# A change to a kernel

A Trainium2 kernel in raw Bass. Each change is traced through the code before it is run; then its result is given, and at the end why.

## The inputs

From the reference program:

~~~python
D_MODEL = 1024
BATCH = 1
SEQ = 256
DEPTH = 2
N_META = 16
HEAD_DIM = 64
N_Q_HEADS = 8
N_KV_HEADS = 2
GROUP = N_Q_HEADS // N_KV_HEADS
ATTN_WIDTH = N_Q_HEADS * HEAD_DIM
KV_WIDTH = N_KV_HEADS * HEAD_DIM
WINDOW = 128
BLOCK = 128
CONV_CH = D_MODEL // 2
CONV_WIDTH = 31
N_BUCKETS = 32
MAX_DISTANCE = 128
D_FF = 2816
N_EXPERTS = 8
TOP_K = 2
D_EXPERT = 1408
N_DENSE = (DEPTH + 1) // 2
N_MOE = DEPTH // 2
ALPHA = (2 * DEPTH) ** 0.25
BETA = (8 * DEPTH) ** -0.25
LN_EPS = 1e-5
Q_END = ATTN_WIDTH
K_END = Q_END + KV_WIDTH
V_END = K_END + KV_WIDTH
GLU_END = V_END + 2 * CONV_CH
GA_END = GLU_END + D_MODEL
GC_END = GA_END + D_MODEL
IN_WIDTH = GC_END
GRID_W = 64
CTX_LEN = 256
N_MIXERS = 2
N_HEADS = 16
HEAD_DIM_2 = D_MODEL // N_HEADS
NA_KH = 8
NA_KW = 16
NA_QCB = NA_KW
NA_KCB = 2 * NA_KW
WA_KV_HEADS = 4
WA_GROUPS = N_HEADS // WA_KV_HEADS
WA_WINDOW = 128
WA_BLOCK = 128
FFN_RES = 0.5
ROPE_BASE = 10000.0
N_MOD = 9
ALPHA_2 = (2 * DEPTH) ** 0.25
NEG_INF = -1e30
def setup_inputs(seed=0):
    out = dict(first_inputs(seed))
    for name, value in second_inputs(seed + 1).items():
        if name != "x":
            out[name + "_2"] = value
    return out
def setup_inputs(seed=0):
    import zlib
    import numpy as np
    out = dict(_drawn_inputs(seed))
    spreads = {}
    factors = {'conv_b': 4.659,
     'conv_ln_g': 14.112,
     'conv_ln_b': 26.286,
     'sinks': 23.664,
     'ctx_2': 121.39,
     'b_mod_2': 7.934,
     'na_rpb_2': 64.0,
     'wa_sinks_2': 143.894,
     'rel_bias': 2.817,
     'c_ctx_2': 3.21}
    for name, (base, spread) in spreads.items():
        noise = np.random.default_rng([zlib.crc32(name.encode()), seed]).standard_normal(out[name].shape)
        drawn = base * np.exp(spread * noise) if base else spread * noise
        out[name] = __import__('jax').numpy.asarray(drawn.astype(out[name].dtype))
    for name, factor in factors.items():
        out[name] = (out[name] * factor).astype(out[name].dtype)
    return out
~~~

## The kernel

This version passes the check below. Parts that the changes do not touch are left out, as marked.

~~~python
import math
from contextlib import ExitStack, nullcontext
import numpy as np
import concourse.bass as bass
import concourse.mybir as mybir
F32 = mybir.dt.float32
F32R = mybir.dt.float32r
U32 = mybir.dt.uint32
ACT = mybir.ActivationFunctionType
ALU = mybir.AluOpType
AX_X = mybir.AxisListType.X
P = 128
D = 1024
KC = D // P
NMETA, SEQ, CTX = 16, 256, 256
L1 = NMETA + SEQ
T2 = SEQ + CTX
# ... lines 18 to 21 left out
HD = 64
SCALE = HD ** -0.5
D_EXP = 1408
KH = D_EXP // P
# ... lines 26 to 29 left out
TAPS = 31
# ... lines 31 to 36 stand in the diff
RAW_SLOTS = 4
# ... lines 38 to 41 left out
U_ROW, U_AT = 320, 48
# ... lines 43 to 49 left out
MOD_STEPS = 2 * 9 * D // 256
MOD_EXPERTS = 6
MOD_PER_EXPERT = MOD_STEPS // MOD_EXPERTS
BW = 400
RPB_R, RPB_C = 15, 31
RPB_LEN = 16 * RPB_R * RPB_C
C_ID, C_PERM, C_COS, C_SIN = 0, 128, 256, 512
C_NAM, C_WAM, C_IOTA, C_END = 768, 832, 1344, 1352
# ... lines 58 to 64 left out
V_BM = V_DW + 2 * KCV * TAPS
# ... lines 66 to 101 left out
    def __init__(self, name, prev, kinds, cols, steps=None):
        self.name, self.prev, self.next, self.kinds, self.cols, self.steps = name, prev, None, kinds, cols, steps
        self.n = len(kinds)
        self.first = self.a0 = self.d0 = 0
        if prev is not None:
            prev.next = self
            self.first, self.a0, self.d0 = prev.first + prev.n, prev.evacs("a"), prev.evacs("d")
        self.p0, self.pieces = self.piece(0, 0), PIECES * self.n
# ... lines 110 to 121 left out
    def evacs(self, kind, s=None):
        d = self.kinds[:s].count("d")
        return self.d0 + d if kind == "d" else self.a0 + len(self.kinds[:s]) - d
# ... lines 125 to 157 left out
    ph = {}
    prev = None
    def add(name, kinds, cols=None, steps=None):
# ... lines 161 to 174 left out
    add_steps("naqkv", "a", linear_steps(eight * 2 + list(range(8, 12)), [LAT] * 8 + [CTXT] * 8 + [BOTH] * 4))
# ... lines 176 to 178 left out
    add_steps("waqkv", "a", linear_steps(list(range(6)) + [4, 5], [LAT] * 6 + [CTXT] * 2))
# ... lines 180 to 184 left out
    def __init__(self, ph, name, half, source, host, first, var, rstd, make):
        self.name, self.half, self.source, self.host, self.first = name, half, ph[source], ph[host], first
        self.q = self.ORDER.index((name, half))
        self.c0 = (LAT, CTXT)[half][0]
        self.t = slice(half * SEQ, half * SEQ + SEQ)
        self.mean, self.centre, self.var, self.rstd, self.make = 0, {0: (0, KC)}, var, rstd, make
        self.squares = {0: (0, 4), 1: (4, KC)}
        self.layer, self.idx = {"b1": (0, 0), "2a0": (0, 3), "2n0": (0, 6), "2b0": (1, 0), "2a1": (1, 3)}[name]
        self.table = ["2a0", "2n0", "2b0", "2a1", "b1"].index(name)
        self.gcol = {"2a0": V_B, "2n0": V_B + 16, "2b0": V_B + 32, "2a1": V_B + 48, "b1": V_LN2 + 16}[name]
    def base(self, c=0):
# ... lines 196 to 208 left out
    last = {n: ph[n].n - KH - KC for n in ("fa0", "fb0", "fa1")}
# ... lines 210 to 215 left out
    def __init__(self, sem):
        self.sem, self.n, self.off = sem, 0, 0
    def inc(self, ins, by=1):
        self.n += by
        ins.then_inc(self.sem, by)
        return ins
    @property
    def value(self):
        return self.n + self.off
def build(nc, ins, out):
    ph = plan()
# ... lines 227 to 232 left out
    ctx = ExitStack()
    with ctx:
        def sb(name, shape, dt=F32, where=None):
            return (where or ctx).enter_context(nc.sbuf_tensor(name, shape, dt))
        def sem(name):
            return ctx.enter_context(nc.semaphore(name))
# ... lines 239 to 245 left out
        UH2, UL2 = [t[:, U_AT:U_AT + KC * T2].rearrange("p (k t) -> p k t", k=KC) for t in (UHF, ULF)]
        TMP = sb("TMP", [P, 4, T2])
# ... lines 248 to 250 left out
        CST = sb("CST", [P, C_END])
        VEC = sb("VEC", [P, V_END])
        MOD = sb("MOD", [P, 2, MOD_STEPS, 2])
# ... lines 254 to 260 left out
        SK2 = sb("SK2", [P, 16])
        NSK1 = sb("NSK1", [P, 2, 8])
        NSK2 = sb("NSK2", [P, 16])
        NM = sb("NM", [P, 8])
        NMX = sb("NMX", [P, 8])
        DEN = sb("DEN", [P, 8])
        ESK = sb("ESK", [P, 8])
        RDEN = sb("RDEN", [P, 8])
# ... lines 269 to 275 left out
        FREE = sb("FREE", [P, 16])
        AB = sb("AB", [P, 5, 2, 2, KC])
# ... lines 278 to 285 left out
        MTILE = [MRAW[:, :], TMP[:, :, :].rearrange("p a b -> p (a b)")]
        SIL, HT = SILHT[:, 0:2, :], SILHT[:, 2:4, :]
# ... lines 288 to 298 stand in the diff
            CONV = sb("CONV", [P, KCV, L1], where=region)
            KZ = sb("KZ", [P, 2, L1], where=region)
# ... lines 301 to 307 left out
            with ExitStack() as sub:
                Q1 = sb("Q1", [P, 5, L1], where=sub)
                B1 = [sb(f"B1_{q}", [P, 8, n], where=sub) for q, n in enumerate((NMETA, NMETA + P, L1))]
# ... lines 311 to 317 stand in the diff
        mod_rows = nc.dram_tensor("mod_rows", (4, 2, MOD_STEPS, 256), F32, kind="Internal").ap()
        na_bias = nc.dram_tensor("na_bias", (8, 2, 64, 2, 2, SEQ), F32, kind="Internal").ap()
        IDENT = CST[:, C_ID:C_ID + P]
# ... lines 321 to 327 left out
        s_pc = sem("s_pc")
# ... lines 329 to 334 left out
        s_eva = sem("s_eva")
        s_evd = sem("s_evd")
        s_ms = sem("s_ms")
        s_uh = sem("s_uh")
        s_ul = sem("s_ul")
# ... lines 340 to 351 left out
        s_dve = sem("s_dve")
        s_sc = sem("s_sc")
        s_sb = sem("s_sb")
        s_ex = sem("s_ex")
        s_tp = sem("s_tp")
        s_pt = sem("s_pt")
        s_pv = sem("s_pv")
        s_o = sem("s_o")
        s_rd = sem("s_rd")
        s_ot = sem("s_ot")
# ... lines 362 to 368 stand in the diff
        s_nb = sem("s_nb")
# ... lines 370 to 387 left out
        s_rsw = sem("s_rsw")
        s_rope = sem("s_rope")
# ... lines 390 to 403 left out
        U_BEFORE = ["win0", "ffn", "win1", "moe", "fa0", "fa0.1", "naqkv", "naqkv.1", "fb0", "fb0.1", "fa1", "fa1.1",
                    "waqkv", "waqkv.1", "fb1"]
        U_IDX = {n: k for k, n in enumerate(U_BEFORE)}
# ... lines 407 to 413 left out
        LN_BASE, base = {}, 0
# ... lines 415 to 420 left out
        SIL_BASE, base = {}, 0
# ... lines 422 to 424 left out
        HID_BASE, base = {}, 0
# ... lines 426 to 430 left out
        atts = {}
        unit = kvn = its = 0
        for name, nq, groups, inner, values in (
                ("b0", 3, 1, 4, 1), ("b1", 2, 1, 4, 1), ("na", 4, 1, 8, 8), ("wa", 2, 2, 4, 2)):
            a = atts[name] = Att()
# ... lines 436 to 442 stand in the diff
                a.layer = int(name[1])
                a.qts = [(0, NMETA), (NMETA, P), (NMETA + P, P)][-nq:]
                a.keys = [(0, NMETA), (0, NMETA + P), (0, L1)][-nq:]
                a.vt = [(0, NMETA), (NMETA, P), (NMETA + P, P)]
            else:
                a.layer = 0 if name == "na" else 1
# ... lines 449 to 464 stand in the diff
            a.hi = a.qts[-1][0] + a.qts[-1][1]
# ... lines 466 to 469 left out
        def slot_piece(p, t):
            x = PIECES * GATES_FROM + t + PIECE_SLOTS - 1
# ... lines 472 to 482 stand in the diff
            own = ([1, 0] if r == 0 else [2]) if len(a.qts) == 3 else [r]
            units = []
            for x, qt in enumerate(own):
                k0, nk = a.keys[qt]
                at = (0, 0) if x == 0 else (SEQ, 3 * P)
# ... lines 488 to 505 stand in the diff
            t = layer * 72 + idx * KC + c
# ... lines 507 to 537 left out
        def _(sp):
# ... lines 539 to 576 left out
            for i in range(DEPTH):
# ... lines 578 to 583 left out
                else:
                    for s, (_, _, k, _) in enumerate(ph["wo0"].steps[:RAW_SLOTS]):
                        load(ph["wo0"], s, ins["w_o"][0][k])
# ... lines 587 to 598 stand in the diff
                            load(ph["wo0"], s, ins["w_o"][0][k])
# ... lines 600 to 602 left out
            sp.wait_ge(s_ln, LN_BASE["2b1"] + KC)
# ... lines 604 to 606 left out
        def _(pool):
# ... lines 608 to 610 left out
            pool.memset(FREE[:, 0:1], 0.0).then_inc(s_mpc, 2)
            pool.memset(FREE[:, 1:2], 0.0).then_inc(s_mev, 2)
# ... lines 613 to 619 stand in the diff
                for qr in range(4):
                    for h in range(16):
                        src = bass.AP(tensor=rpb_rows.tensor,
                                      offset=h * RPB_R * RPB_C + (7 - qr) * RPB_C + 15,
                                      ap=[[RPB_LEN - 1, 64], [RPB_C, 4], [1, 64]])
                        dst = na_bias[h // 2, qr % 2, :, qr // 2, h % 2, :].rearrange("q (r k) -> q r k", r=4)
                        pool.dma_start(dst, src).then_inc(s_nas, 16)
            def bias_row_copies(layer):
                if layer == 0:
                    pool.wait_ge(s_brow, 4)
# ... lines 630 to 640 stand in the diff
                pool.memset(HPAD[:, :, 0:TAPS - 1], 0.0).then_inc(s_ms, 1)
                pool.wait_ge(s_ms, 4 + i)
                for half in range(2):
                    other = 1 - half
                    pool.memset(KZ[other * HD:other * HD + HD, half, :], 0.0).then_inc(s_zero, 1)
# ... lines 646 to 718 left out
            for c in range(KC):
                if c >= 4:
                    pool.wait_ge(s_ul, KC * U_IDX["fa0"] + c - 3)
                pool.tensor_scalar(TMP[:, c % 4, 0:CTX], H[:, c, L1:TALL], mod(0, 1, c, 1), mod(0, 0, c, 1),
                                   ALU.mult, ALU.add).then_inc(s_um, 1)
            for c in range(KC):
                x = H[:, c, L1:TALL]
                pool.tensor_scalar(x, x, ALPHA, None, ALU.mult).then_inc(s_hnew, 1)
            pool.wait_ge(s_ul, KC * (U_IDX["fa0"] + 1))
# ... lines 728 to 763 stand in the diff
            def piece_product(p, s, h, groups, arrives=None):
# ... lines 765 to 769 left out
                for g, x in order:
                    ps, terms, opens, closes = groups[g]
                    if arrives and g == 0:
                        pe.wait_ge(arrives[0], arrives[1][x])
                    col, mh, ml = terms[x]
# ... lines 775 to 849 left out
            def half_sum(hn, j):
# ... lines 851 to 853 left out
                if j == hn.var:
                    pe.wait_ge(s_s2p, (KC - 1) * (hn.q + 1))
                    pe.matmul(PS[7][:, 0:SEQ], ONES[:, :], TMP[:, 1, hn.t], start=True, stop=True).then_inc(s_hv, 1)
            def turned_pairs(r0, r1):
# ... lines 858 to 865 stand in the diff
                seen = []
                for s, (t, e, k, (c0, n)) in enumerate(p.steps):
# ... lines 868 to 917 left out
            def first_attention(i):
                a, p = atts[f"b{i}"], ph[f"win{i}"]
                def values():
                    pe.wait_ge(s_eva, p.evacs("a", GATES_FROM))
                    pe.wait_ge(s_evd, p.evacs("d", GATES_FROM))
                    pe.wait_ge(s_zero, 4 * (i + 1))
                    for j, (c, nt) in enumerate(a.vt):
                        last = pe.transpose(PS[6][0:nt, j * P:(j + 1) * P], Q1[:, 4, c:c + nt], IDENT)
                    last.then_inc(s_vt, 1)
                def scores(t):
                    if t >= 2:
                        pe.wait_ge(s_ex, a.unit0 + t - 1)
                    for _, it, half, qt, nk, _, at, _ in slot_units(a, t):
                        q0, nq = a.qts[qt]
                        last = pe.matmul(PS[4 + t % 2][0:nq, at:at + nk], Q1[:, it, q0:q0 + nq], KZ[:, half, 0:nk],
                                         start=True, stop=True)
                    last.then_inc(s_sc, 1)
# ... lines 935 to 947 left out
                def times_values(t):
# ... lines 949 to 953 left out
                    for y, (_, _, half, qt, _, tiles, _, to) in enumerate(units):
                        q0, nq = a.qts[qt]
                        for x, j in enumerate(tiles):
                            nt = a.vt[j][1]
# ... lines 958 to 962 left out
                def slot(t):
# ... lines 964 to 969 left out
                    if 0 <= t - 3 < SLOTS:
                        times_values(t - 3)
# ... lines 972 to 1040 stand in the diff
            pe.matmul(PS[6][0:8, 0:BW], RB[:, :], OHT[:, 0:BW], start=True, stop=True).then_inc(s_brow, 1)
# ... lines 1042 to 1073 left out
            in_steps("naqkv")
# ... lines 1075 to 1080 left out
            in_steps("waqkv")
# ... lines 1082 to 1090 left out
        def _(act):
# ... lines 1092 to 1243 left out
            def first_attention(i):
                a = atts[f"b{i}"]
                def values():
                    act.wait_ge(s_vt, a.kv0 + 1)
                    for half in range(2):
                        d = slice(half * HD, half * HD + HD)
                        act.activation(VZ[0:NMETA, half, d], PS[6][0:NMETA, d], ACT.Copy)
                        last = act.activation(VZ[:, half, P:3 * P].rearrange("p (j d) -> p j d", d=P)[:, :, d],
                                              PS[6][:, P:3 * P].rearrange("p (j d) -> p j d", d=P)[:, :, d], ACT.Copy)
                    last.then_inc(s_vs, 1)
                def exps(t):
                    act.wait_ge(s_sb, a.unit0 + t + 1)
                    for b, it, half, qt, nk, _, at, _ in slot_units(a, t):
                        nq = a.qts[qt][1]
                        act.activation(SB1[0:nq, t % 4, at:at + nk], PS[4 + t % 2][0:nq, at:at + nk], ACT.Exp,
                                       bias=NM[0:nq, b:b + 1], accum_out=DEN[0:nq, b:b + 1])
                        last = act.activation(ESK[0:nq, b:b + 1], SK1[0:nq, a.layer, 2 * it + half:2 * it + half + 1], ACT.Exp,
                                              bias=NM[0:nq, b:b + 1])
                    last.then_inc(s_ex, 1)
# ... lines 1263 to 1269 left out
                def copy_turned(t):
                    act.wait_ge(s_tp, a.unit0 + t + 1)
                    for _, _, _, qt, _, tiles, _, to in slot_units(a, t):
                        nq = a.qts[qt][1]
                        last = act.activation(PT1[0:NMETA, t % 2, to:to + nq], PS[6][0:NMETA, to:to + nq], ACT.Copy)
                        if len(tiles) > 1:
                            last = act.activation(PT1[:, t % 2, P:len(tiles) * P], PS[6][:, P:len(tiles) * P], ACT.Copy)
                    last.then_inc(s_pt, 1)
                def slot(t):
# ... lines 1279 to 1286 left out
                    if t >= 6 and t % 4 == 2:
                        it = (t - 6) // 4
                        act.wait_ge(s_pv, a.unit0 + 4 * (it + 1))
                        act.activation(AO[:, it, a.lo:a.hi], PS[7][:, a.lo:a.hi], ACT.Copy).then_inc(s_ao, 1)
# ... lines 1291 to 1354 stand in the diff
            act.wait_ge(s_vec, 16)
            norm("emb", H, H, V_EMB, 0, L1, u=plain_u("win0", 0, L1, "emb"))
            act.wait_ge(s_brow, 2)
            act.activation(BROW[:, 0:BW], PS[6][0:8, 0:BW], ACT.Copy).then_inc(s_brow, 1)
# ... lines 1359 to 1388 left out
                def rounded_out(it0, it1):
                    for it in range(it0, it1):
                        act.wait_ge(s_ao, 4 * i + it + 1)
                        act.activation(UH1[:, it, c0:c0 + n], AO[:, it, c0:c0 + n], ACT.Copy).then_inc(s_ath, 1)
# ... lines 1393 to 1433 left out
            in_steps("naqkv", qkv_copies("naqkv"))
# ... lines 1435 to 1438 left out
            in_steps("waqkv", qkv_copies("waqkv"))
# ... lines 1440 to 1447 left out
        def _(dve):
            own = Tally(s_dve)
# ... lines 1450 to 1466 stand in the diff
                dve.wait_ge(s_hi, p.piece(s, h) + 1)
                dve.tensor_tensor(WL[slot][:, 0:hi - lo], RAW[:, p.raw(s), lo:hi],
                                  WH[slot][:, 0:hi - lo].bitcast(F32), ALU.subtract).then_inc(s_lo, 1)
            def ahead(p, s, pieces=range(PIECES)):
                later = p.step_ahead(s)
# ... lines 1472 to 1643 left out
            def first_attention(i):
# ... lines 1645 to 1654 left out
                def biased(t):
                    dve.wait_ge(s_sc, a.unit0 + t + 1)
                    units = slot_units(a, t)
                    for _, it, half, qt, nk, _, at, _ in units:
                        nq = a.qts[qt][1]
                        ps = PS[4 + t % 2][0:nq, at:at + nk]
# ... lines 1661 to 1670 left out
                    last.then_inc(s_sb, 1)
                return normalised, biased
            def rotated(r0, r1):
# ... lines 1674 to 1743 stand in the diff
# ... lines 1744 to 1880 left out
    both = np.stack([g, u], 2).reshape(e, KC, P, 2, KH, P)
# ... lines 1882 to 1956 left out
~~~

## The check

Each version is built for the chip and then run in the instruction-level simulator with its race detector on. The run must end, and the outputs must be finite and agree with the reference within bounds. A version can fail by a data race, a semaphore race, a deadlock, NaN or inf, wrong values, a read of memory that it has not written, or a refusal by the build. The simulator fills memory that was never written with NaN and refuses most reads of bytes that still belong to an earlier tile. The race detector takes semaphore waits and drains, with what follows from them, as order. Queue order serves between TensorE's matmuls and transposes, except in the row-tile case below; on another engine it does not order a compute instruction's write after an earlier compute instruction's read, whatever the distance. It also counts as data races, when nothing orders them, two engines on one PSUM bank and 32-partition quadrant, reads included; two matmuls from different row tiles of one tiling mode into one bank and quadrant; and two Pool instructions in which different Q7 cores both read or both write the same 16 partitions, the cores being counted from each operand's start partition. A wait on an engine's compute instruction covers its earlier compute instructions. Most reads of SBUF or PSUM bytes last written under another tensor's name are refused, padding included.

## Change 1, to the kernel above

~~~diff
--- before.py
+++ after.py
@@ -31,6 +31,7 @@
 GATES_FROM = 7
 ROPE = [8, 9, 0, 1, 2, 3, 4, 5, 6, 7]
 ROPE_STEPS = {5: (0, 2), 6: (2, 4), 7: (4, 6)}
+ROPE_EARLY = 6
 SLOTS = 16
 NBUCK = 32
 NEG = -1e30
@@ -288,11 +289,9 @@
         CBB = [t[:, :].rearrange("p (t e c) -> p t e c", t=2, e=2) for t in (STD, RSTD)]
         with ExitStack() as region:
             QKV = sb("QKV", [P, 24, T2], where=region)
-            NB = sb("NB", [P, 2, 2, SEQ], where=region)
-            QS2 = sb("QS2", [P, 2, T2], where=region)
             SB2 = sb("SB2", [P, 4, T2], where=region)
-            PT2 = sb("PT2", [P, 2, T2], where=region)
-            OS2 = sb("OS2", [P, 4, P], where=region)
+            PT2 = sb("PT2", [P, 4, T2], where=region)
+            OS2 = sb("OS2", [P, 2, 4, P], where=region)
         with ExitStack() as region:
             SG = sb("SG", [P, 16, L1], where=region)
             HPAD = sb("HPAD", [P, KCV, TAPS - 1 + L1], where=region)
@@ -311,7 +310,8 @@
             with ExitStack() as sub:
                 MIXH = sb("MIXH", [P, KC, U_ROW], F32R, sub)
                 MIXL = sb("MIXL", [P, KC, U_ROW], F32R, sub)
-        PS = [ctx.enter_context(nc.psum_tensor(f"PS{b}", [P, 512], F32)) for b in range(8)]
+        PSA = ctx.enter_context(nc.psum_tensor("PS", [P, 8, 512], F32))
+        PS = [PSA[:, b, :] for b in range(8)]
         bias_row = nc.dram_tensor("bias_row", (8, 1, 2 * BW), F32, kind="Internal").ap()
         bias_rows = nc.dram_tensor("bias_rows", (8, P, 2 * BW), F32, kind="Internal").ap()
         rpb_rows = nc.dram_tensor("rpb_rows", (64, RPB_LEN), F32, kind="Internal").ap()
@@ -362,7 +362,6 @@
         s_ath = sem("s_ath")
         s_atl = sem("s_atl")
         s_zero = sem("s_zero")
-        s_stq = sem("s_stq")
         s_vt = sem("s_vt")
         s_vs = sem("s_vs")
         s_nbd = [sem(f"s_nbd{h}") for h in range(2)]
@@ -436,7 +435,7 @@
             a.name, a.groups, a.inner, a.values = name, groups, inner, values
             a.units = 2 * nq
             a.unit0, a.it0, a.kv0 = unit, its, kvn
-            unit += SLOTS if name[0] == "b" else a.units * groups * inner
+            unit += SLOTS if name[0] == "b" else nq * groups * inner
             its += groups * inner
             kvn += values
             if name[0] == "b":
@@ -449,16 +448,11 @@
                 a.qts = [(0, P), (P, P), (2 * P, P), (3 * P, P)][:nq]
                 a.keys = [(0, T2), (0, T2), (SEQ, CTX), (SEQ, CTX)][:nq]
                 a.vt = [(j * P, P) for j in range(4)]
-                a.qs, a.sbf, a.pt, a.os = QS2, SB2, PT2, OS2
                 first_v = 16 if name == "na" else 10
-                a.vsrc = a.vdst = [QKV[:, first_v + v, :] for v in range(values)]
-                if name == "na":
-                    a.keysof = lambda it, grp, c0, n: QKV[:, bass.ds(8 + it, 1), c0:c0 + n].rearrange("p a t -> p (a t)")
-                    a.valuesof = lambda it, grp, nt, col: QKV[0:nt, bass.ds(16 + it, 1), col:col + HD]\
-                        .rearrange("p a t -> p (a t)")
-                else:
-                    a.keysof = lambda it, grp, c0, n: QKV[:, 8 + grp, c0:c0 + n]
-                    a.valuesof = lambda it, grp, nt, col: QKV[0:nt, 10 + grp, col:col + HD]
+                a.vsrc = [QKV[:, first_v + v, :] for v in range(values)]
+                a.chunk = (lambda it: it) if name == "na" else (lambda it: it // 4)
+                a.key0, a.value0 = 8, first_v
+                a.total = nq * groups * inner
                 a.uh, a.ul = UH2, UL2
             a.sink = name != "na"
             a.lo = a.qts[0][0]
@@ -472,11 +466,9 @@
             return (p, *divmod(x, PIECES)) if x < p.pieces else (p.next, *divmod(x - p.pieces, PIECES))
         def multiplied(eng, p, s):
             eng.wait_ge(s_pc, p.piece(s, PIECES - 1) + 1)
-        def unit_of(a, u):
-            half, qt = divmod(u, len(a.qts))
+        def seen_by(a, qt):
             k0, nk = a.keys[qt]
-            tiles = [j for j, (c, n) in enumerate(a.vt) if c >= k0 and c + n <= k0 + nk]
-            return half, qt, k0, nk, tiles
+            return k0, nk, [j for j, (c, n) in enumerate(a.vt) if c >= k0 and c + n <= k0 + nk]
         def slot_units(a, t):
             it, r = divmod(t, 4)
             half, r = divmod(r, 2)
@@ -488,18 +480,14 @@
                 tiles = [j for j, (c, n) in enumerate(a.vt) if c + n <= nk]
                 units.append((2 * (t % 4) + x, it, half, qt, nk, tiles) + at)
             return units
-        def freed(a, it, u, ring):
-            base = a.unit0 + it * a.units
-            if u >= ring:
-                return base + u - ring + 1
-            return base - a.units + max(v for v in range(a.units) if v % ring == u) + 1
-        def later_unit(a, it, u, more):
-            if u < a.units:
-                return it, u
-            return (it + 1, u - a.units) if more else None
-        def reach(eng, sm, value):
-            if not (isinstance(value, int) and value <= 0):
-                eng.wait_ge(sm, value)
+        def value_at(a, v):
+            return len(a.qts) * (v - 2) + 3
+        def out_at(a, it):
+            return len(a.qts) * (it + 1) + 1
+        def turned_bank(r):
+            return PS[1 + 2 * (r % 2)][:, 0:SEQ] if r < ROPE_EARLY else PS[7][:, SEQ:T2]
+        def window_bias_of(it):
+            return TMP[:, 2 * (it % 2):2 * (it % 2) + 2, :]
         def vec(col, n=1):
             return VEC[:, col:col + n]
         def mod(layer, idx, c, s):
@@ -587,12 +575,12 @@
                 if i == 0:
                     a = atts["na"]
                     sp.wait_ge(s_nas, 16 * 64)
-                    sp.wait_ge(s_pc, ph["naqkv"].p0)
-                    with sp.Fori(0, a.inner) as it:
-                        for half in range(2):
-                            sp.wait_ge(s_sb, a.unit0 + it * a.units - a.units + half * len(a.qts) + 2)
-                            sp.dma_start(NB[:, :, half, :], na_bias[it][:, :, :, half, :].rearrange("r q a k -> (r q) a k"))\
-                                .then_inc(s_nbd[half], 16)
+                    sp.wait_ge(s_ul, KC * (U_IDX["naqkv.1"] + 1))
+                    for it in range(a.inner):
+                        if it >= 2:
+                            sp.wait_ge(s_sb, a.unit0 + len(a.qts) * (it - 2) + 2)
+                        sp.dma_start(window_bias_of(it), na_bias[it].rearrange("r q a h k -> (r q) a (h k)"))\
+                            .then_inc(s_nbd[it % 2], 16)
                 if i == 0:
                     for s, (_, _, k, _) in enumerate(ph["wo0"].steps):
                         if s >= RAW_SLOTS:
@@ -613,7 +601,6 @@
             pool.memset(FREE[:, 2:3], 0.0).then_inc(s_mr[0], 16)
             pool.memset(FREE[:, 3:4], 0.0).then_inc(s_mr[1], 16)
             pool.memset(FREE[:, 4:5], 0.0).then_inc(s_ot, 8)
-            pool.memset(FREE[:, 5:6], 0.0).then_inc(s_stq, 16)
             def window_bias():
                 pool.dma_start(rpb_rows, ins["na_rpb"].to_broadcast([64, RPB_LEN])).then_inc(s_rpb, 16)
                 pool.wait_ge(s_rpb, 16)
@@ -630,11 +617,6 @@
                     pool.dma_start(bias_row.rearrange("h a w -> h (a w)"), BROW[:, :]).then_inc(s_browd, 16)
                     pool.wait_ge(s_browd, 16)
                     pool.dma_start(bias_rows, bias_row.to_broadcast([8, P, 2 * BW])).then_inc(s_browd, 16)
-            def stage_queries(a, it, half, src, c0, n):
-                reach(pool, s_sc, a.unit0 + it * a.units - (0 if half else a.units // 2))
-                r = slice(HD * half, HD * half + HD)
-                pool.tensor_copy(a.qs[r, half, 0:n], src[r, bass.ds(it, 1), c0:c0 + n]
-                                 .rearrange("p a t -> p (a t)")).then_inc(s_stq, 1)
             for i in range(DEPTH):
                 if i == 1:
                     pool.wait_ge(s_pc, ph["win1"].p0)
@@ -728,36 +710,13 @@
             two_halves("b1")
             two_halves("2a0")
             a = atts["na"]
-            pool.wait_ge(s_evd, ph["naqkv"].d0)
-            pool.wait_ge(s_stq, 2 * a.it0)
-            pool.memset(QS2[:, :, :], 0.0).then_inc(s_zero, 1)
-            pool.wait_ge(s_eva, ph["naqkv"].evacs("a"))
-            pool.wait_ge(s_zero, 9)
-            with pool.Fori(0, a.inner) as it:
-                for half in range(2):
-                    pool.wait_ge(s_nbd[half], (it + 1) * 16)
-                    pool.wait_ge(s_stq, 2 * (a.it0 + it) + half)
-                    mask = CST[:, C_NAM:C_NAM + 64].rearrange("p (a k) -> p a k", a=1).to_broadcast([P, 4, 64])
-                    for qt in range(2):
-                        nbv = NB[:, qt, half, :].rearrange("p (r k) -> p r k", r=4)
-                        last = pool.tensor_tensor(nbv, nbv, mask, ALU.add)
-                    last.then_inc(s_nb, 1)
-                    pool.wait_ge(s_nb, 2 * it + half + 1)
-                    stage_queries(a, it, half, QKV, 0, T2)
-            pool.wait_ge(s_stq, 2 * atts["wa"].it0)
+            mask = CST[:, C_NAM:C_NAM + 64].rearrange("p (a k) -> p a k", a=1).to_broadcast([P, 16, 64])
+            for it in range(a.inner):
+                pool.wait_ge(s_nbd[it % 2], 16 * (it // 2 + 1))
+                nbv = window_bias_of(it).rearrange("p a (r k) -> p (a r) k", k=64)
+                pool.tensor_tensor(nbv, nbv, mask, ALU.add).then_inc(s_nb, 1)
             for name in ("2n0", "2b0", "2a1"):
                 two_halves(name)
-            a = atts["wa"]
-            pool.wait_ge(s_evd, ph["waqkv"].d0)
-            pool.wait_ge(s_stq, 2 * a.it0)
-            pool.memset(QS2[:, :, :], 0.0).then_inc(s_zero, 1)
-            pool.wait_ge(s_zero, 10)
-            for grp in range(a.groups):
-                pool.wait_ge(s_rope, (6, 10)[grp])
-                with pool.Fori(0, a.inner) as i:
-                    for half in range(2):
-                        stage_queries(a, i + grp * a.inner, half, QKV, 0, SEQ)
-            pool.wait_ge(s_stq, 2 * (a.it0 + a.groups * a.inner))
             modulate("fb1", "2n1", 1, 6, SEQ)
         @block.tensor
         def _(pe):
@@ -858,8 +817,8 @@
                 for r in range(r0, r1):
                     pe.wait_ge(s_eva, ph["waqkv"].evacs("a", ROPE[r] // 2 + 1))
                     if r >= 2:
-                        pe.wait_ge(s_rope, r - 1)
-                    pe.matmul(PS[1 + 2 * (r % 2)][:, 0:SEQ], CST[:, C_PERM:C_PERM + P], QKV[:, ROPE[r], 0:SEQ],
+                        pe.wait_ge(s_rope, r - 1 if r < ROPE_EARLY else r)
+                    pe.matmul(turned_bank(r), CST[:, C_PERM:C_PERM + P], QKV[:, ROPE[r], 0:SEQ],
                               start=True, stop=True).then_inc(s_rsw, 1)
             def in_steps(name):
                 p = ph[name]
@@ -972,69 +931,82 @@
                 return slot
             def attention(name):
                 a = atts[name]
-                def values():
-                    for v, src in enumerate(a.vsrc):
-                        if v >= 2:
-                            pe.wait_ge(s_vs, a.kv0 + v - 1)
-                        for j, (c, nt) in enumerate(a.vt):
-                            last = pe.transpose(PS[3 + v % 2][0:nt, j * P:(j + 1) * P], src[:, c:c + nt], IDENT)
-                        last.then_inc(s_vt, 1)
-                def scores(it, u, grp):
-                    half, qt, k0, nk, _ = unit_of(a, u)
-                    q0, nq = a.qts[qt]
-                    if qt == 0:
-                        pe.wait_ge(s_stq, 2 * (a.it0 + it) + half + 1)
-                    reach(pe, s_ex, freed(a, it, u, 3))
-                    pe.matmul(PS[u % 3][0:nq, 0:nk], a.qs[:, half, q0:q0 + nq], a.keysof(it, grp, k0, nk),
-                              start=True, stop=True).then_inc(s_sc, 1)
-                def turn(it, u):
-                    half, qt, k0, nk, tiles = unit_of(a, u)
-                    nq = a.qts[qt][1]
-                    pe.wait_ge(s_ex, a.unit0 + it * a.units + u + 1)
-                    reach(pe, s_pt, freed(a, it, u, 2))
-                    for x, j in enumerate(tiles):
-                        c, nt = a.vt[j]
-                        last = pe.transpose(PS[3 + u % 2][0:nt, x * P:x * P + nq],
-                                            a.sbf[0:nq, u % 4, c - k0:c - k0 + nt], IDENT[0:nq, 0:nq])
+                n = len(a.qts)
+                def value(v):
+                    if v < 2:
+                        bank = PS[4 + v]
+                    else:
+                        bank = PS[7]
+                        pe.wait_ge(s_atl, a.it0 + v - 2)
+                    for j, (c, nt) in enumerate(a.vt):
+                        last = pe.transpose(bank[:, j * P:(j + 1) * P], a.vsrc[v][:, c:c + nt], IDENT)
+                    last.then_inc(s_vt, 1)
+                def scores(g):
+                    it, qt = divmod(g, n)
+                    k0, nk, _ = seen_by(a, qt)
+                    if g >= 2:
+                        pe.wait_ge(s_ex, a.unit0 + g - 1)
+                    if name == "wa" and qt == 0 and it >= 4:
+                        pe.wait_ge(s_rope, ROPE_EARLY + it - 3)
+                    for half in range(2):
+                        r = slice(HD * half, HD * half + HD)
+                        last = pe.matmul(PS[2 * (g % 2) + half][:, 0:nk], QKV[r, it, qt * P:(qt + 1) * P],
+                                         QKV[r, a.key0 + a.chunk(it), k0:k0 + nk], start=True, stop=True)
+                    last.then_inc(s_sc, 1)
+                def turn(g):
+                    k0, nk, tiles = seen_by(a, g % n)
+                    pe.wait_ge(s_ex, a.unit0 + g + 1)
+                    if g:
+                        pe.wait_ge(s_pt, a.unit0 + g)
+                    else:
+                        pe.wait_ge(s_vs, a.kv0 + 2)
+                    for half in range(2):
+                        for x, j in enumerate(tiles):
+                            c = a.vt[j][0] - k0
+                            last = pe.transpose(PS[4 + half][:, x * P:(x + 1) * P], SB2[:, 2 * (g % 2) + half, c:c + P], IDENT)
                     last.then_inc(s_tp, 1)
-                def times_values(it, u, grp):
-                    half, qt, k0, nk, tiles = unit_of(a, u)
-                    nq = a.qts[qt][1]
-                    reach(pe, s_o, freed(a, it, u, 2))
-                    pe.wait_ge(s_pt, a.unit0 + it * a.units + u + 1)
-                    for x, j in enumerate(tiles):
-                        nt = a.vt[j][1]
-                        last = pe.matmul(PS[5 + u % 2][0:nq, 0:HD], a.pt[0:nt, u % 2, x * P:x * P + nq],
-                                         a.valuesof(it, grp, nt, j * P + HD * half),
-                                         start=(x == 0), stop=(x == len(tiles) - 1))
+                def times_values(g):
+                    it, qt = divmod(g, n)
+                    _, _, tiles = seen_by(a, qt)
+                    pe.wait_ge(s_pt, a.unit0 + g + 1)
+                    pe.wait_ge(s_vs, a.kv0 + a.chunk(it) + 1)
+                    if g:
+                        pe.wait_ge(s_o, a.unit0 + g)
+                    for half in range(2):
+                        out = PS[6][:, HD * half:HD * half + HD]
+                        for x, j in enumerate(tiles):
+                            last = pe.matmul(out, PT2[:, 2 * (g % 2) + half, x * P:(x + 1) * P],
+                                             QKV[:, a.value0 + a.chunk(it), j * P + HD * half:j * P + HD * half + HD],
+                                             start=(x == 0), stop=(x == len(tiles) - 1))
                     last.then_inc(s_pv, 1)
-                def pair(i, grp, more):
-                    it = i + grp * a.inner
-                    for u in range(a.units):
-                        if u:
-                            turn(it, u)
-                        later = later_unit(a, it, u + 3, more)
-                        if later:
-                            scores(*later, grp)
-                        times_values(it, u, grp)
-                    if more:
-                        turn(it + 1, 0)
-                    pe.wait_ge(s_o, a.unit0 + it * a.units + a.units)
-                    reach(pe, s_atl, a.it0 + it)
-                    for q, (q0, nq) in enumerate(a.qts):
-                        last = pe.transpose(PS[7][:, q0:q0 + nq], a.os[0:nq, q, :], IDENT[0:nq, 0:nq])
+                def out_turned(it):
+                    pe.wait_ge(s_o, a.unit0 + n * (it + 1))
+                    pe.wait_ge(s_atl, a.it0 + it)
+                    pe.wait_ge(s_vs, a.kv0 + min(it + 3, a.values))
+                    if name == "wa":
+                        pe.wait_ge(s_rope, len(ROPE))
+                    for qt in range(n):
+                        last = pe.transpose(PS[7][:, qt * P:(qt + 1) * P], OS2[:, it % 2, qt, :], IDENT)
                     last.then_inc(s_ot, 1)
-                values()
-                pe.wait_ge(s_vs, a.kv0 + a.values)
-                for grp in range(a.groups):
-                    if grp:
-                        turned_pairs(6, 10)
-                    for u in range(3):
-                        scores(grp * a.inner, u, grp)
-                    turn(grp * a.inner, 0)
-                    with pe.Fori(0, a.inner - 1) as i:
-                        pair(i, grp, True)
-                    pair(a.inner - 1, grp, False)
+                scores(0)
+                value(0)
+                value(1)
+                scores(1)
+                for g in range(a.total + 2):
+                    if g + 2 < a.total:
+                        scores(g + 2)
+                    if g < a.total:
+                        turn(g)
+                    if 1 <= g <= a.total:
+                        times_values(g - 1)
+                    if name == "wa" and ROPE_EARLY + g < len(ROPE):
+                        turned_pairs(ROPE_EARLY + g, ROPE_EARLY + g + 1)
+                    for v in range(2, a.values):
+                        if g == value_at(a, v):
+                            value(v)
+                    for it in range(a.total // n):
+                        if g == out_at(a, it):
+                            out_turned(it)
             pe.wait_ge(s_ms, 3)
             norm("emb", H, ONES, 0, L1, s_x, lambda c: 16)
             pe.wait_ge(s_btab, 16 * 3)
@@ -1291,64 +1263,47 @@
                 return slot
             def attention(name):
                 a = atts[name]
-                def exps(it, u):
-                    half, qt, k0, nk, _ = unit_of(a, u)
-                    nq = a.qts[qt][1]
-                    b = u % 4
-                    reach(act, s_o, freed(a, it, u, 4))
-                    act.wait_ge(s_sb, a.unit0 + it * a.units + u + 1)
-                    last = act.activation(a.sbf[0:nq, b, 0:nk], PS[u % 3][0:nq, 0:nk], ACT.Exp, bias=NM[0:nq, b:b + 1],
-                                          accum_out=DEN[0:nq, b:b + 1])
+                n = len(a.qts)
+                def exps(g):
+                    it, qt = divmod(g, n)
+                    _, nk, _ = seen_by(a, qt)
+                    act.wait_ge(s_sb, a.unit0 + g + 1)
+                    for half in range(2):
+                        b = 2 * (g % 2) + half
+                        last = act.activation(SB2[:, b, 0:nk], PS[b][:, 0:nk], ACT.Exp, bias=NM[:, b:b + 1],
+                                              accum_out=DEN[:, b:b + 1])
                     if a.sink:
-                        c = 2 * it + half
-                        col = SK2[:, bass.ds(c, 1)]
-                        last = act.activation(ESK[0:nq, b:b + 1], col[0:nq, :], ACT.Exp, bias=NM[0:nq, b:b + 1])
+                        b = 2 * (g % 2)
+                        last = act.activation(ESK[:, b:b + 2], ESK[:, b:b + 2], ACT.Exp)
                     last.then_inc(s_ex, 1)
-                def copy_turned(it, u):
-                    half, qt, k0, nk, tiles = unit_of(a, u)
-                    nq = a.qts[qt][1]
-                    reach(act, s_pv, freed(a, it, u, 2))
-                    act.wait_ge(s_tp, a.unit0 + it * a.units + u + 1)
-                    if nq == P and all(a.vt[j][1] == P for j in tiles):
-                        act.activation(a.pt[:, u % 2, 0:len(tiles) * P], PS[3 + u % 2][:, 0:len(tiles) * P],
-                                       ACT.Copy).then_inc(s_pt, 1)
-                    else:
-                        for x, j in enumerate(tiles):
-                            nt = a.vt[j][1]
-                            last = act.activation(a.pt[0:nt, u % 2, x * P:x * P + nq],
-                                                  PS[3 + u % 2][0:nt, x * P:x * P + nq], ACT.Copy)
-                        last.then_inc(s_pt, 1)
-                def values():
-                    for v, dst in enumerate(a.vdst):
-                        act.wait_ge(s_vt, a.kv0 + v + 1)
-                        if all(nt == P for _, nt in a.vt):
-                            last = act.activation(dst, PS[3 + v % 2][:, :], ACT.Copy)
-                        else:
-                            for j, (c, nt) in enumerate(a.vt):
-                                last = act.activation(dst[0:nt, j * P:(j + 1) * P], PS[3 + v % 2][0:nt, j * P:(j + 1) * P],
-                                                      ACT.Copy)
-                        last.then_inc(s_vs, 1)
-                def pair(i, grp, more):
-                    it = i + grp * a.inner
-                    for u in range(a.units):
-                        if u:
-                            copy_turned(it, u)
-                        later = later_unit(a, it, u + 2, more)
-                        if later:
-                            exps(*later)
-                    if more:
-                        copy_turned(it + 1, 0)
+                def copy_turned(g):
+                    _, nk, _ = seen_by(a, g % n)
+                    act.wait_ge(s_tp, a.unit0 + g + 1)
+                    if g >= 2:
+                        act.wait_ge(s_pv, a.unit0 + g - 1)
+                    for half in range(2):
+                        last = act.activation(PT2[:, 2 * (g % 2) + half, 0:nk], PS[4 + half][:, 0:nk], ACT.Copy)
+                    last.then_inc(s_pt, 1)
+                def value(v):
+                    act.wait_ge(s_vt, a.kv0 + v + 1)
+                    act.activation(a.vsrc[v], PS[4 + v if v < 2 else 7], ACT.Copy).then_inc(s_vs, 1)
+                def rounded_out(it):
                     act.wait_ge(s_ot, a.it0 + it + 1)
-                    act.activation(a.uh[:, bass.ds(it, 1), a.lo:a.hi].rearrange("p a t -> p (a t)"),
-                                   PS[7][:, a.lo:a.hi], ACT.Copy).then_inc(s_ath, 1)
-                values()
-                for grp in range(a.groups):
-                    for u in range(2):
-                        exps(grp * a.inner, u)
-                    copy_turned(grp * a.inner, 0)
-                    with act.Fori(0, a.inner - 1) as i:
-                        pair(i, grp, True)
-                    pair(a.inner - 1, grp, False)
+                    act.activation(UH2[:, it, 0:n * P], PS[7][:, 0:n * P], ACT.Copy).then_inc(s_ath, 1)
+                value(0)
+                value(1)
+                exps(0)
+                for g in range(a.total + 3):
+                    if 1 <= g <= a.total:
+                        copy_turned(g - 1)
+                    if g + 1 < a.total:
+                        exps(g + 1)
+                    for v in range(2, a.values):
+                        if g == value_at(a, v) + 1:
+                            value(v)
+                    for it in range(a.total // n):
+                        if g == out_at(a, it) + 1:
+                            rounded_out(it)
             for s in range(AHEAD):
                 for h in range(PIECES):
                     high(ph["win0"], s, h)
@@ -1450,17 +1405,6 @@
             def link(ins):
                 own.inc(ins)
                 dve.wait_ge(s_dve, own.value)
-            class looped:
-                def __init__(self, i, n_iter, per):
-                    self.i, self.n_iter, self.per = i, n_iter, per
-                def __enter__(self):
-                    self.n0 = own.n
-                    own.off = 0 if isinstance(self.i, int) else self.i * self.per
-                def __exit__(self, *a):
-                    assert own.n - self.n0 == self.per, (own.n - self.n0, self.per)
-                    own.off = 0
-                    if not isinstance(self.i, int):
-                        own.n = self.n0 + self.per * self.n_iter
             def low(p, s, h):
                 lo, hi = bounds(p, s, h)
                 slot = p.piece_slot(s, h)
@@ -1674,70 +1618,72 @@
                 for r in range(r0, r1):
                     dve.wait_ge(s_rsw, r + 1)
                     x, t = QKV[:, ROPE[r], 0:SEQ], TMP[:, r % 2, 0:SEQ]
-                    own.inc(dve.tensor_tensor(t, PS[1 + 2 * (r % 2)][:, 0:SEQ], CST[:, C_SIN:C_SIN + SEQ], ALU.mult))
+                    own.inc(dve.tensor_tensor(t, turned_bank(r), CST[:, C_SIN:C_SIN + SEQ], ALU.mult))
                     link(dve.tensor_tensor(x, x, CST[:, C_COS:C_COS + SEQ], ALU.mult))
                     dve.tensor_tensor(x, x, t, ALU.add).then_inc(s_rope, 1)
             def attention(name):
                 a = atts[name]
-                def has_bias(u):
-                    return unit_of(a, u)[3] == T2
-                def biased(it, u):
-                    half, qt, k0, nk, _ = unit_of(a, u)
-                    q0, nq = a.qts[qt]
-                    b = u % 4
-                    reach(dve, s_ex, freed(a, it, u, 4))
-                    dve.wait_ge(s_sc, a.unit0 + it * a.units + u + 1)
-                    ps = PS[u % 3]
-                    if has_bias(u):
-                        n = SEQ
+                n = len(a.qts)
+                inverse = {}
+                def biased(g):
+                    it, qt = divmod(g, n)
+                    _, nk, _ = seen_by(a, qt)
+                    b = 2 * (g % 2)
+                    dve.wait_ge(s_sc, a.unit0 + g + 1)
+                    both = PSA[:, b:b + 2, 0:nk]
+                    if nk == T2:
                         if name == "na":
-                            bias = NB[:, qt, half, :]
+                            bias = window_bias_of(it)[:, qt, :].rearrange("p (h k) -> p h k", h=2)
                             if qt == 0:
-                                dve.wait_ge(s_nb, 2 * it + half + 1)
+                                dve.wait_ge(s_nb, it + 1)
                         else:
-                            bias = CST[:, C_WAM + SEQ * qt:C_WAM + SEQ * (qt + 1)]
-                        link(dve.tensor_tensor(ps[0:nq, 0:n], ps[0:nq, 0:n], bias, ALU.add))
+                            bias = CST[:, C_WAM + SEQ * qt:C_WAM + SEQ * (qt + 1)].rearrange("p (h k) -> p h k", h=1)\
+                                .to_broadcast([P, 2, SEQ])
+                        near = PSA[:, b:b + 2, 0:SEQ]
+                        link(dve.tensor_tensor(near, near, bias, ALU.add))
                     if a.sink:
-                        link(dve.tensor_reduce(NMX[0:nq, b:b + 1], ps[0:nq, 0:nk], AX_X, ALU.max, negate=True))
-                        nsk = NSK2[:, bass.ds(2 * it + half, 1)]
-                        dve.tensor_tensor(NM[0:nq, b:b + 1], NMX[0:nq, b:b + 1], nsk[0:nq, :], ALU.min).then_inc(s_sb, 1)
+                        link(dve.tensor_reduce(NMX[:, b:b + 2], both, AX_X, ALU.max, negate=True))
+                        link(dve.tensor_tensor(NM[:, b:b + 2], NMX[:, b:b + 2], NSK2[:, 2 * it:2 * it + 2], ALU.min))
+                        dve.tensor_tensor(ESK[:, b:b + 2], NM[:, b:b + 2], SK2[:, 2 * it:2 * it + 2], ALU.add).then_inc(s_sb, 1)
                     else:
-                        dve.tensor_reduce(NM[0:nq, b:b + 1], ps[0:nq, 0:nk], AX_X, ALU.max,
-                                          negate=True).then_inc(s_sb, 1)
-                def scaled(it, u):
-                    half, qt, k0, nk, _ = unit_of(a, u)
-                    nq = a.qts[qt][1]
-                    b = u % 4
+                        dve.tensor_reduce(NM[:, b:b + 2], both, AX_X, ALU.max, negate=True).then_inc(s_sb, 1)
+                def inverted(g):
+                    b = 2 * (g % 2)
+                    dve.wait_ge(s_ex, a.unit0 + g + 1)
                     if a.sink:
-                        link(dve.tensor_tensor(DEN[0:nq, b:b + 1], DEN[0:nq, b:b + 1], ESK[0:nq, b:b + 1], ALU.add))
-                    link(dve.reciprocal(RDEN[0:nq, b:b + 1], DEN[0:nq, b:b + 1]))
-                    dve.wait_ge(s_pv, a.unit0 + it * a.units + u + 1)
-                    dve.tensor_scalar(a.os[0:nq, qt, HD * half:HD * half + HD], PS[5 + u % 2][0:nq, 0:HD],
-                                      RDEN[0:nq, b:b + 1], None, ALU.mult).then_inc(s_o, 1)
-                def pair(i, grp, more):
-                    it = i + grp * a.inner
-                    reach(dve, s_ot, a.it0 + it)
-                    for u in range(a.units):
-                        later = later_unit(a, it, u + 3, more)
-                        if later:
-                            biased(*later)
-                        dve.wait_ge(s_ex, a.unit0 + it * a.units + u + 1)
-                        scaled(it, u)
+                        link(dve.tensor_tensor(DEN[:, b:b + 2], DEN[:, b:b + 2], ESK[:, b:b + 2], ALU.add))
+                    if g >= 2:
+                        dve.wait_ge(s_o, a.unit0 + g - 1)
+                    own.inc(dve.reciprocal(RDEN[:, b:b + 2], DEN[:, b:b + 2]))
+                    inverse[g] = own.value
+                def scaled(g):
+                    it, qt = divmod(g, n)
+                    b = 2 * (g % 2)
+                    dve.wait_ge(s_dve, inverse[g])
+                    dve.wait_ge(s_pv, a.unit0 + g + 1)
+                    if qt == 0 and it >= 2:
+                        dve.wait_ge(s_ot, a.it0 + it - 1)
+                    dve.tensor_tensor(OS2[:, it % 2, qt, :].rearrange("p (h d) -> p h d", h=2),
+                                      PS[6][:, 0:P].rearrange("p (h d) -> p h d", h=2),
+                                      RDEN[:, b:b + 2].rearrange("p (h d) -> p h d", d=1).to_broadcast([P, 2, HD]),
+                                      ALU.mult).then_inc(s_o, 1)
+                def rest_out(it):
                     dve.wait_ge(s_ath, a.it0 + it + 1)
-                    uu = slice(a.lo, a.hi)
-                    dve.tensor_tensor(a.ul[:, bass.ds(it, 1), uu].rearrange("p a t -> p (a t)"),
-                                      PS[7][:, a.lo:a.hi],
-                                      a.uh[:, bass.ds(it, 1), uu].rearrange("p a t -> p (a t)").bitcast(F32),
+                    dve.tensor_tensor(UL2[:, it, 0:n * P], PS[7][:, 0:n * P], UH2[:, it, 0:n * P].bitcast(F32),
                                       ALU.subtract).then_inc(s_atl, 1)
-                per = sum(has_bias(u) + 1 + 2 * a.sink for u in range(a.units))
-                for grp in range(a.groups):
-                    if grp:
-                        rotated(6, 10)
-                    for u in range(3):
-                        biased(grp * a.inner, u)
-                    with dve.Fori(0, a.inner - 1) as i, looped(i, a.inner - 1, per):
-                        pair(i, grp, True)
-                    pair(a.inner - 1, grp, False)
+                biased(0)
+                for g in range(a.total + 3):
+                    if g + 1 < a.total:
+                        biased(g + 1)
+                    if g < a.total:
+                        inverted(g)
+                    if 1 <= g <= a.total:
+                        scaled(g - 1)
+                    if name == "wa" and ROPE_EARLY + g < len(ROPE):
+                        rotated(ROPE_EARLY + g, ROPE_EARLY + g + 1)
+                    for it in range(a.total // n):
+                        if g == out_at(a, it) + 1:
+                            rest_out(it)
             def conv(layer, c0, n, lo, hi):
                 for w in range(lo, hi):
                     for c in range(KCV):
~~~

### Trace

1. The diff, hunk by hunk.
- Constant `ROPE_EARLY = 6`.
- SBUF: `NB`, `QS2` removed; `PT2` to 4 slots; `OS2` to `[P, 2, 4, P]`.
- PSUM: one tensor `PSA` `[P, 8, 512]`; `PS[b]` are its banks.
- `s_stq` removed.
- Unit count becomes `nq * groups * inner`: 32 for na, 16 for wa.
- Attention fields: `chunk`, `key0`, `value0`, `total`.
- Helpers: `seen_by`, `value_at`, `out_at`, `turned_bank` (PS[1], PS[3], `PS[7][:, SEQ:T2]`), `window_bias_of` (TMP rows 0:2, 2:4).
- SP: bias DMA into TMP; `s_ul`, `s_sb`, `s_nbd[it % 2]`.
- Pool: `s_stq` memset, `stage_queries` and both `QS2` memsets removed; mask add on TMP, `s_nb`.
- PE `turned_pairs`: new `s_rope` wait and bank.
- PE attention: scores in banks 0-3, turns and values 0 and 1 in 4-5, products 6, later values and output 7.
- ACT attention: `SB2`, `PT2`, `ESK`, `UH2`.
- DVE: `looped` removed; `rotated` bank; attention on `NM`, `ESK`, `RDEN`, `OS2`, `UL2`.

2. Space and shapes. Floats per partition: `NB` -1024, `QS2` -1024, `PT2` +1024, `OS2` +512, net -512. `PSA` is 8 x 2 KiB = 16 KiB. The DMA source `(r q) a (h k)` is [128, 2, 512], matching two TMP rows. The Pool view is [128, 16, 64] in SBUF, both operands from partition 0. Each DVE `tensor_tensor` has at most one PSUM input. No refusal arises here.

3. Bases. `unit0`: na 32, wa 64. `it0`: na 8, wa 16. `kv0`: na 2, wa 10. Each of `s_sc`, `s_sb`, `s_ex`, `s_tp`, `s_pt`, `s_pv`, `s_o` gains 1 per g in the new code, so na spans 32 to 64.

4. Row tiles in `scores`. Half 0 reads partitions 0-63, half 1 reads 64-127: two row tiles. The Trainium skill, "TensorE: Matmul & The Clock Gate", takes the row tile from the operands' start partition. The output is `PS[2 * (g % 2) + half]`: row tile 0 only ever writes banks 0 and 2, row tile 64 banks 1 and 3. Could two row tiles meet in one bank? The bank index carries `half`, so no.

5. Score ring. `scores(g)` for g = 2 waits `s_ex >= 33`, set by `exps(0)`, the last reader of banks 0-1. `biased(0)` precedes `exps(0)` through `s_sb >= 33`. For g = 31 the wait is 62, `exps(29)`, banks 2-3. `biased(g)` rewrites `NM` and `ESK` slot b after `s_sc >= unit0 + g + 1`, which follows `exps(g - 2)`. Closed through TensorE.

6. `DEN` and `ESK` against `inverted`. DVE order: `biased(0)`; g = 0: `biased(1)`, `inverted(0)`; g = 1: `biased(2)`, `inverted(1)`. `exps(2)` rewrites `DEN[0:2]` after `s_sb` from `biased(2)`, later on DVE than the reciprocal of `inverted(0)`, which that wait covers. In wa, `inverted(0)` reads `ESK` under `link`, so `biased(2)` writes it after a wait. `RDEN`: `dve.wait_ge(s_o, a.unit0 + g - 1)` holds the rewrite until `scaled(g - 2)`, issued at trip g - 1. All three are ordered.

7. `SB2` ring. `exps(g)` overwrites what `turn(g - 2)` read. ACT trip g - 1 runs `copy_turned(g - 2)` first, waiting `s_tp >= unit0 + g - 1`. For g = 2 that is 33, `turn(0)`. That wait protects the slot.

8. Banks 4-6, `PT2`. `turn(g)` waits `s_pt >= unit0 + g`; `turn(0)` waits `s_vs >= kv0 + 2` for the two value copies. `copy_turned(g)` waits `s_pv >= unit0 + g - 1`. `times_values(g)` waits `s_o >= unit0 + g`. Both halves share bank 6, but half 0's group ends before half 1's `start=True`; the Trainium skill, "PSUM — Partial Sum Buffer", says that flag clears bits and keeps data. Half 0's sum survives.

9. Bank 7 in na. `value_at`: v = 2 at g = 3, 3 at 7, 7 at 23. `out_at`: it = 0 at 5, 1 at 9, 7 at 33, inside `range(34)`. Sequence: value 2, out 0, value 3, out 1. `value(3)` waits `s_atl >= 9`, `rest_out(0)`. `out_turned(0)` waits `s_vs >= 5`, the copy of value 2. `rest_out` follows `rounded_out` through `s_ath`. `times_values(8)` needs `s_vs >= 5`, copied at ACT trip 4. ACT and DVE reach trip 34 in `range(35)`. The bank alternates cleanly.

10. Deadlock in na. PE trip g `scores(g + 2)` needs `exps(g)`, ACT trip g - 1, which needs `turn(g - 2)` and `times_values(g - 4)`, earlier trips. `value(3)` at PE trip 7 needs DVE trip 6: `biased(7)` (scores from PE trip 5), `scaled(5)` (PE trip 6), `rounded_out(0)` at ACT trip 6. All issued earlier. `scaled(8)` waits `s_ot >= 9`, PE trip 5. No cycle.

11. TMP as bias. The DMA for it = 2 waits `s_sb >= 34`, `biased(1)`, the last reader of slot 0 (qt 2 and 3 have nk = 256, no bias). For it = 7: 32 + 20 + 2 = 54, `biased(21)`, it = 5, qt = 1. Pool waits `s_nbd` 16, 16, 32, 32; the next DMA on a semaphore follows `s_nb`, hence Pool's wait. The first DMAs wait `s_ul` past "naqkv.1". The bodies of `two_halves` and the order of its last TMP reads are left out. Later Pool TMP use after na is also left out.

12. Rope in wa. n = 2; `ROPE[6..9]` = 4..7. `turned_pairs(6)` at PE trip 0 waits `s_rope >= 6`; r = 9 waits 9, so each write of bank 7 follows the previous DVE read. `scores` for it = 4 waits `s_rope >= 7`, for it = 7 waits 10: the rotations of rows 4 and 7. Rows 0-3 with keys in row 8: `scores(0)` holds no `s_rope` wait and writes banks 0-1, `scores(1)` banks 2-3; `rotated(4)` reads bank 1, `rotated(5)` bank 3. The removed Pool line `pool.wait_ge(s_rope, (6, 10)[grp])` ordered queries after rotation through `s_stq`; it is gone. Does anything replace it? The passing `scores` wrote PS[1] only behind `s_stq`. Among printed new lines `scores(0)` is the first PE instruction; `turned_pairs` for r = 5 waited only `s_rope >= 4`. Lines 1082-1090, which follow `in_steps("waqkv")`, are left out.

13. What r covers there. `ROPE_STEPS` issues r = 4, 5 at step 7, the last of eight waqkv steps. r = 4 waits `s_rope >= 3`, r = 5 waits 4: rows 8, 9, 0, 1 are rotated. So `scores(0)` reading rows 0 and 8 is ordered. Its write is not: half 1 writes PS[1], and `turned_bank(4)` is `PS[1][:, 0:SEQ]`, read by DVE in `rotated(4)`, which raises `s_rope` to 5. PE has seen 4. `scores(1)` (g = 1 < 2, no wait) writes PS[3], `turned_bank(5)`, read in `rotated(5)`. `value(0)`, `value(1)` wait on nothing for v < 2. The first `s_rope >= 6` on PE comes at trip 0, after both. By the printed lines, PE writes of banks 1 and 3 are unordered with DVE reads.

14. Bank 7 halves in wa. `out_turned` waits `s_rope >= 10`, so ACT's later reads follow the last rope read; `rotated(9)` sits at DVE trip 3 and needs `s_rsw` 10, issued at PE trip 3 before `out_turned(0)`. Sound.

15. Weighing. The rings, bank 7 and values close on printed lines. The open fault is step 13: `scores(0)` and `scores(1)` of wa overwrite banks 1 and 3 with no printed wait on `rotated(4)` and `rotated(5)`, the guarding wait having left with the Pool block. An unchanged wait in the omitted lines could close it. The forecast is a data race, ahead of any wrong values it would cause.

Verdict before the run: it fails with a data race (chance of passing: 45 in 100).

### Result

The version passed the check. It also gave the right result on a Trainium2 chip.

## Why change 1 passed

A near version failed with a data race:

~~~text
PsumBankConflict: PSUM bank conflict (core 0): DVE READ(PS) and the earlier PE WRITE(PS) both use PSUM bank 7, partitions 0-31, and nothing orders them: the earlier instruction is PE instruction #23162 and engine DVE is only synchronized with PE instructions through #23160.
Prior Instruction I-27598 :  PE Matmult out=[dt.float32@PS_set+3712:[[4096, 128], [1, 128]]] in=[dt.float32@CST_set:[[1352, 128], [1, 128]], dt.float32@OS2_set+128:[[1024, 128], [1, 128]]] start_tensor_calc=True stop_tensor_calc=True is_transpose=True tile_size=(128, 128) tile_position=(0, 0)  update:S[s_ot]++1
[cut]
~~~

From that version to this one:

~~~diff
--- before.py
+++ after.py
@@ -984,4 +984,6 @@
                     pe.wait_ge(s_atl, a.it0 + it)
                     pe.wait_ge(s_vs, a.kv0 + min(it + 3, a.values))
+                    if name == "wa":
+                        pe.wait_ge(s_rope, len(ROPE))
                     for qt in range(n):
                         last = pe.transpose(PS[7][:, qt * P:(qt + 1) * P], OS2[:, it % 2, qt, :], IDENT)
~~~

The riskiest spot is bank 7 in wa, which this change gives two users. `turned_bank(r)` for r ≥ 6 is `PS[7][:, SEQ:T2]`, and `out_turned` writes columns 0:256. The earlier kernel kept the rope in banks 1 and 3. With n = 2, `out_at(a, 0)` is 3, so PE trip 3 issues the rope matmul for r = 9 and then `out_turned(0)`. Its other waits (`s_o >= 66`, `s_atl >= 16`, `s_vs >= 12`) do not cover `rotated(9)`. The line `pe.wait_ge(s_rope, len(ROPE))` does.

The near version lacks that line. Its message names a transpose to `PS_set+3712` (7 × 512 + 128) from `OS2_set+128` that updates `s_ot`: the qt = 1 transpose. The DVE read is the `turned_bank(9)` read, the only DVE use of bank 7 that the added wait newly orders: `turned_pairs` for r = 9 already waits `s_rope >= 9`. And #23160, the last PE instruction DVE is synchronized with, is likely the rope matmul.

The rule: two engines on one bank and quadrant need an order even at disjoint columns. The message applies it, and the Trainium skill, "PSUM — Partial Sum Buffer", agrees: such a pair raises `PSUM_COLLISION` when the two accesses meet in time. No chip run of the near version is shown.

The race on banks 1 and 3 forecast in the trace was not reported. The ordering before wa attention is not printed.

The trace in hindsight. Step 13 went wrong at "Its write is not": no printed line gives the order, and it took the order to be absent. Step 15 was wrong in "the guarding wait having left with the Pool block": it took Pool's removed `s_rope` wait, passed on through `s_stq`, for the only guard. Step 12 examined only the old `scores`. The removed code shows more. The old attention began with `values()`, whose v = 0 transposes wrote `PS[3 + v % 2]`, bank 3, with no wait for v < 2, and `rotated(5)` read that bank. That kernel passed, so something outside the diff already put PE after `rotated(5)`, and so after `rotated(4)`. It is likely a wait in the omitted lines, and step 15 should have ranked the suspicion as probably closed. Step 14 found the deciding line but named only "ACT's later reads"; the message shows that PE's own transpose is the colliding access. The counts in steps 2 to 12 hold on recount.

To carry over. When a removed block takes a wait with it, check the old version's first unguarded access to the same PSUM bank on that engine before calling a race: if it passed, an order exists outside the diff. When a change puts a second user into free columns of a bank, look for an order between every two accesses to one quadrant of it on different engines, reads included.
